# A change to a kernel

A Trainium2 kernel in Tile. Each change is traced through the code before it is run; then its result is given, and at the end why.

## The inputs

From the reference program:

~~~python
D_MODEL = 2048
BATCH = 1
SEQ = 256
DEPTH = 2
MIX_WIDTH = D_MODEL
ATTN_WIDTH = MIX_WIDTH // 2
RWKV_WIDTH = MIX_WIDTH - ATTN_WIDTH
HEAD_DIM = 64
ATTN_HEADS = ATTN_WIDTH // HEAD_DIM
ATTN_KV_HEADS = 4
ATTN_GROUP = ATTN_HEADS // ATTN_KV_HEADS
KV_WIDTH = ATTN_KV_HEADS * HEAD_DIM
WINDOW = 128
ATTN_BLOCK = WINDOW
ROPE_THETA = 10000.0
RWKV_HEAD = 64
RWKV_HEADS = RWKV_WIDTH // RWKV_HEAD
DECAY_LORA = max(32, int(round(1.8 * RWKV_WIDTH ** 0.5 / 32)) * 32)
AAA_LORA = max(32, int(round(1.8 * RWKV_WIDTH ** 0.5 / 32)) * 32)
MV_LORA = max(32, int(round(1.3 * RWKV_WIDTH ** 0.5 / 32)) * 32)
GATE_LORA = max(32, int(round(0.6 * RWKV_WIDTH ** 0.8 / 32)) * 32)
RWKV_GN_EPS = 64e-5
FFN_HIDDEN = -(-8 * D_MODEL // (3 * 256)) * 256
LN_EPS = 1e-5
N_MOD = 6
DEEPNORM_ALPHA = (2.0 * DEPTH) ** 0.25
DEEPNORM_BETA = (8.0 * DEPTH) ** -0.25
ATTN_COLS = ATTN_WIDTH + 2 * KV_WIDTH
RWKV_COLS = 3 * RWKV_WIDTH + DECAY_LORA + AAA_LORA + GATE_LORA
~~~

The reference program's inputs, by name, type and shape:

~~~text
x: float32 [1, 256, 2048]
c: float32 [1, 2048]
positions: int32 [1, 256]
w_ada: float32 [2, 2048, 12288]
b_ada: float32 [2, 12288]
w_in: float32 [2, 2048, 4896]
attn_sinks: float32 [2, 16]
rwkv_mu: float32 [2, 3360]
rwkv_w0: float32 [2, 1024]
rwkv_w2: float32 [2, 64, 1024]
rwkv_a0: float32 [2, 1024]
rwkv_a2: float32 [2, 64, 1024]
rwkv_g2: float32 [2, 160, 1024]
rwkv_k_k: float32 [2, 1024]
rwkv_k_a: float32 [2, 1024]
rwkv_r_k: float32 [2, 16, 64]
rwkv_gn_w: float32 [2, 1024]
rwkv_gn_b: float32 [2, 1024]
rwkv_v0: float32 [1, 1024]
rwkv_v1: float32 [1, 1024, 32]
rwkv_v2: float32 [1, 32, 1024]
w_out: float32 [2, 2048, 2048]
ln1_w: float32 [2, 2048]
ln1_b: float32 [2, 2048]
w_gate_up: float32 [2, 2048, 11264]
w_down: float32 [2, 5632, 2048]
ln2_w: float32 [2, 2048]
ln2_b: float32 [2, 2048]
~~~

## The kernel

This version passes the check below. Parts that the changes do not touch are left out, as marked.

~~~python
import math
from contextlib import ExitStack
import concourse.bass as bass
import concourse.tile as tile
from concourse import mybir
from concourse.masks import make_identity
from concourse._compat import with_exitstack
F32 = mybir.dt.float32
F32R = mybir.dt.float32r
I32 = mybir.dt.int32
AF = mybir.ActivationFunctionType
ALU = mybir.AluOpType
AX = mybir.AxisListType
PSUM = bass.MemoryType.PSUM
DRAM = bass.MemoryType.DRAM
P = 128
D = 2048
T = 256
L = 2
KT = D // P
F = 5632
N_IN = 4896
AW = 1024
KVW = 256
RW = 1024
NPAIR = 8
CH = 64
NCH = T // CH
R0 = AW + 2 * KVW
LORA0 = R0 + 3 * RW
THETA = 10000.0
GN_EPS = 64e-5
LN_EPS = 1e-5
ALPHA = (2.0 * L) ** 0.25
DECAY = math.exp(-0.5)
NEG = -3.0e38
TWO_PI = 2.0 * math.pi
@with_exitstack
def hybrid_trunk_kernel(
    ctx: ExitStack,
    tc: tile.TileContext,
# ... lines 42 to 45 left out
):
    nc = tc.nc
    V, S, G, PE = nc.vector, nc.scalar, nc.gpsimd, nc.tensor
    dma = nc.sync.dma_start
    const = ctx.enter_context(tc.tile_pool(name="const", bufs=1))
    lhsp = ctx.enter_context(tc.tile_pool(name="lhsp", bufs=17))
    wp = ctx.enter_context(tc.tile_pool(name="wp", bufs=2))
    adap = ctx.enter_context(tc.tile_pool(name="adap", bufs=1))
    acc_ps = ctx.enter_context(tc.tile_pool(name="acc_ps", bufs=4, space=PSUM))
    ps = ctx.enter_context(tc.tile_pool(name="ps", bufs=4, space=PSUM))
    dram = ctx.enter_context(tc.tile_pool(name="dram", bufs=1, space=DRAM))
    def bank(name="mb"):
        return ps.tile([P, 512], F32, tag="mb", name=name)
    ident = const.tile([P, P], F32, name="ident")
    make_identity(nc, ident)
    bones = const.tile([P, P], F32, name="bones")
# ... lines 62 to 64 left out
    cent = const.tile([P, P], F32, name="cent")
    V.scalar_tensor_tensor(cent, bones, -1.0 / 64, ident, ALU.mult, ALU.add)
    rmask = const.tile([P, T], F32, name="rmask")
    V.memset(rmask, 1.0)
    V.memset(rmask.rearrange("p (c s) -> p c s", s=CH)[:, :, 0:1], 0.0)
    amask = const.tile([P, P], F32, name="amask")
    G.memset(amask, 1.0)
    for r0, c0, cmp in ((64, 0, ALU.is_gt), (0, 64, ALU.is_ge), (64, 64, ALU.is_ge)):
        blk = amask[r0:r0 + 64, c0:c0 + 64]
        G.affine_select(out=blk, in_=blk, pattern=[[1, 64]], compare_op=cmp, fill=0.0,
                        base=0, channel_multiplier=-1)
    G.memset(amask[0:64, 0:64], 0.0)
    wmask = const.tile([P, 2, P], F32, name="wmask")
    G.memset(wmask, 0.0)
    G.affine_select(out=wmask[:, 0, :], in_=wmask[:, 0, :], pattern=[[1, P]],
                    compare_op=ALU.is_gt, fill=NEG, base=0, channel_multiplier=-1)
    G.affine_select(out=wmask[:, 1, :], in_=wmask[:, 1, :], pattern=[[-1, P]],
                    compare_op=ALU.is_ge, fill=NEG, base=0, channel_multiplier=1)
    tinit = const.tile([P, 8, 32], F32, name="tinit")
# ... lines 84 to 86 left out
        G.affine_select(out=blk, in_=blk, pattern=[[-4, 8], [1, 32]], compare_op=ALU.is_equal,
                        fill=0.0, base=-q, channel_multiplier=0)
    mhalf = const.tile([P, 8], F32, name="mhalf")
    G.memset(mhalf, -0.5)
    PC = {}
    par = [const.tile([P, 2, P], F32, name=f"par{l}") for l in range(L)]
    DN = 27 + 8 * 6
    der = [const.tile([P, DN], F32, name=f"der{l}") for l in range(L)]
    mods = [const.tile([P, 6 * KT], F32, name=f"mods{l}") for l in range(L)]
    nsink = [const.tile([P, 16], F32, name=f"nsink{l}") for l in range(L)]
    with tc.tile_pool(name="setup", bufs=1) as sp:
        for l in range(L):
            prow = sp.tile([P, 2, P], F32, tag="prow", name=f"prow{l}")
# ... lines 100 to 122 left out
            V.tensor_copy(par[l].rearrange("p a b -> p (a b)"), pt[:, 0:2 * P])
    def prm(l, nm, i, n=1):
        o = PC[nm] + i
        return par[l][:, o // P, o % P:o % P + n]
    DO = {"omu": 0, "w0h": 27, "a0h": 35, "kah": 43, "okah": 51, "v0h": 59, "kkh": 67}
    def drv(l, nm, i, n=1):
        return der[l][:, DO[nm] + i:DO[nm] + i + n]
    for l in range(L):
# ... lines 131 to 139 left out
    cond = const.tile([P, KT], F32, name="cond")
    dma(cond, c.rearrange("b (p j) -> (b p) j", j=KT))
    S.activation(cond, cond, AF.Silu)
    cosk = const.tile([P, 2, 32], F32, name="cosk")
    sink_ = const.tile([P, 2, 32], F32, name="sink_")
    cosq = const.tile([P, 2, 32], F32, name="cosq")
    sinq = const.tile([P, 2, 32], F32, name="sinq")
    with tc.tile_pool(name="rope", bufs=1) as rp:
        import numpy as np
        inv = (np.float32(THETA) ** (-np.arange(0, 64, 2, dtype=np.float32) / np.float32(64))).astype(np.float32)
        invt = rp.tile([P, 32], F32, name="invt")
        for i in range(32):
            G.memset(invt[:, i:i + 1], float(inv[i]))
        posi = rp.tile([P, 2], I32, name="posi")
        dma(posi, positions.rearrange("b (t p) -> p (b t)", p=P), allow_slow_non_contiguous=True)
        posf = rp.tile([P, 2], F32, name="posf")
        V.tensor_copy(posf, posi)
        ang = rp.tile([P, 2, 32], F32, name="ang")
        for t in range(2):
            V.tensor_scalar_mul(ang[:, t, :], invt, posf[:, t:t + 1])
        kf = rp.tile([P, 2, 32], F32, name="kf")
# ... lines 161 to 166 left out
        for cc in (c1, c2, c3):
            V.scalar_tensor_tensor(ang, kf, -cc, ang, ALU.mult, ALU.add)
        lim = 3.1415925
        rc = rp.tile([P, 2, 32], F32, name="rc")
        V.tensor_scalar_add(rc, ang, math.pi / 2)
        wrap = rp.tile([P, 2, 32], F32, name="wrap")
# ... lines 173 to 180 left out
    def ada_steps(l, mod, half):
        src = w_ada[l].rearrange("(p j) n -> p j n", j=KT)
        n0 = mod * D + half * 1024
        acc = adap.tile([P, 1024], F32, tag="aacc", name="aacc")
        for j in range(KT):
            t = adap.tile([P, 1024], F32, tag="ast", name="ast", bufs=3)
            dma(t, src[:, j, n0:n0 + 1024])
            if j == 0:
                V.tensor_scalar_mul(acc, t, cond[:, 0:1])
            else:
                V.scalar_tensor_tensor(acc, t, cond[:, j:j + 1], acc, ALU.mult, ALU.add)
            yield
        col = mod * KT + half * 8
        for q in range(2):
            b = bank()
            for i in range(4):
                PE.transpose(b[:, i * P:(i + 1) * P], acc[:, (4 * q + i) * P:(4 * q + i + 1) * P], ident)
            V.reduce_sum(mods[l][:, col + 4 * q:col + 4 * q + 4], b.rearrange("p (i k) -> p i k", k=P), axis=AX.X)
        m = mods[l][:, col:col + 8]
        V.scalar_tensor_tensor(m, m, 1.0 if mod in (1, 4) else 0.0, prm(l, "b_ada", col, 8), ALU.add, ALU.add)
        yield
    def ada_all(units):
        for u in units:
            yield from ada_steps(*u)
    def halves(l, *ms):
        return [(l, m, h) for m in ms for h in (0, 1)]
    for _ in ada_all([(0, 1, 0), (0, 0, 0), (0, 1, 1), (0, 0, 1)]):
        pass
    ada_rest = ada_all(halves(0, 2, 4, 3, 5) + halves(1, 1, 0, 2, 4, 3, 5))
    def pump(n=1):
        for _ in range(n):
            next(ada_rest, None)
    def md(l, mod, kt, n=1):
        return mods[l][:, mod * KT + kt:mod * KT + kt + n]
    def split_lhs(name="lh"):
        return lhsp.tile([P, 2, T], F32R, tag="lhs", name=name)
    def make_u(pool, xt, scale, bias):
        us = []
        for k2 in range(KT // 2):
            b = bank().rearrange("p (k t) -> p k t", k=2)
            for i in range(2):
                for t in range(2):
                    PE.transpose(b[:, i, t * P:(t + 1) * P], xt[t][:, (2 * k2 + i) * P:(2 * k2 + i + 1) * P], ident)
            for i in range(2):
                kt = 2 * k2 + i
                uf = pool.tile([P, T], F32, tag="uf", name="uf", bufs=2)
                S.activation(uf, b[:, i, :], AF.Identity, bias=bias(kt), scale=scale(kt))
                u = split_lhs("u")
                V.tensor_copy(u[:, 0, :], uf)
                V.tensor_tensor(u[:, 1, :], uf, u[:, 0, :].bitcast(F32), ALU.subtract)
                us.append(u)
        return us
    def stream(srcs, W, kts, lhs, pieces, banks, first=True, last=True, pump_every=1):
        nk = max(1, 2048 // W)
        nk = 1 << (nk.bit_length() - 1)
        no = max(1, 1024 // W)
        n = len(kts)
        for i0 in range(0, n, nk):
            m = min(nk, n - i0)
            raw = wp.tile([P, 2048], F32, tag="raw", name="raw", bufs=3)
            rv = raw[:, 0:m * W].rearrange("p (k w) -> p k w", w=W)
            for dst, src in srcs(rv, kts[i0], m):
                dma(dst, src)
            for o0 in range(0, m, no):
                mo = min(no, m - o0)
                hi = wp.tile([P, 1024], F32R, tag="hi", name="hi", bufs=3)
                lo = wp.tile([P, 1024], F32R, tag="lo", name="lo", bufs=2)
                fl = raw[:, o0 * W:(o0 + mo) * W]
                S.copy(hi[:, 0:mo * W], fl)
                V.tensor_tensor(lo[:, 0:mo * W], fl, hi[:, 0:mo * W].bitcast(F32), ALU.subtract)
                for o in range(mo):
                    i = i0 + o0 + o
                    lt = lhs[i]
                    st, sp_ = first and i == 0, last and i == n - 1
                    for t in range(2):
                        xh, xl = lt[:, 0, t * P:(t + 1) * P], lt[:, 1, t * P:(t + 1) * P]
                        for q, (c0, w) in enumerate(pieces):
                            bt = banks[t][q][:, 0:w]
                            PE.matmul(bt, lhsT=xh, rhs=hi[:, o * W + c0:o * W + c0 + w], start=st, stop=False)
                            PE.matmul(bt, lhsT=xh, rhs=lo[:, o * W + c0:o * W + c0 + w], start=False, stop=False)
                        for q, (c0, w) in enumerate(pieces):
                            bt = banks[t][q][:, 0:w]
                            PE.matmul(bt, lhsT=xl, rhs=hi[:, o * W + c0:o * W + c0 + w], start=False, stop=sp_)
                pump(pump_every)
    def acc_banks(n):
        return [[acc_ps.tile([P, 512], F32, tag="acc", name="acc") for _ in range(n)] for _ in range(2)]
    def cols(w, c0, width):
        wv = w.rearrange("(k p) n -> p k n", p=P)
        def f(rv, k0, m):
            return [(rv, wv[:, k0:k0 + m, c0:c0 + width])]
        return f
    yd = dram.tile([L, NPAIR, P, T], F32, name="yd")
    vfirst = dram.tile([NPAIR, P, T], F32, name="vfirst")
    x1d = dram.tile([2, P, D], F32, name="x1d")
    def shift_mix(l, xs, src, ci, rows=P):
        S.activation(xs, src, AF.Copy, scale=drv(l, "omu", ci)[0:rows])
        V.scalar_tensor_tensor(xs[:, 1:T], src[:, 0:T - 1], prm(l, "mu", ci)[0:rows], xs[:, 1:T], ALU.mult, ALU.add)
    def split_y(y):
        yl = split_lhs("yl")
        S.copy(yl[:, 0, :], y)
        V.tensor_tensor(yl[:, 1, :], y, yl[:, 0, :].bitcast(F32), ALU.subtract)
        return yl
    def mixer(l, us, mixp, env):
        ys = [None] * KT
        pb = mixp
        pa_cm = tc.tile_pool(name=f"pre{l}", bufs=1, reuse_waits="tile")
        pa = pa_cm.__enter__()
        bk = acc_banks(1)
        stream(cols(w_in[l], LORA0, 288), 288, list(range(KT)), us, [(0, 288)], bk)
        stl = [pa.tile([P, 512], F32, tag="stg", name="stg", bufs=2) for _ in range(2)]
        for t in range(2):
            S.copy(stl[t][:, 0:288], bk[t][0][:, 0:288])
        xwa = pa.tile([P, T], F32, name="xwa")
        gda = pb.tile([P, T], F32, name="gda")
        gdb = pb.tile([32, T], F32, name="gdb")
        twd = pa.tile([P, T], F32, name="twd")
# ... lines 297 to 308 left out
        vx = pa.tile([P, NPAIR, CH + T], F32, name="vx")
# ... lines 310 to 312 left out
        for q in range(2):
            stv = [pa.tile([P, 512], F32, tag="stg", name="stg", bufs=2) for _ in range(2)]
# ... lines 315 to 327 left out
        if l > 0:
            v1t = pa.tile([P, NPAIR, 32], F32, name="v1t")
            dma(v1t, rwkv_v1[l - 1].rearrange("(q p) n -> p q n", p=P))
            hv = twd[64:96, :]
            b = bank()
            for p in range(NPAIR):
                PE.matmul(b[64:96, 0:T], lhsT=v1t[:, p, :], rhs=vx[:, p, CH:], start=(p == 0), stop=(p == NPAIR - 1))
            S.copy(hv, b[64:96, 0:T])
            for p2 in range(4):
                b = bank()
                v2t = pa.tile([P, T], F32, tag="w2a2", name="v2t", bufs=2)
                dma(v2t[64:96, :], rwkv_v2[l - 1, :, p2 * T:(p2 + 1) * T])
                for i in range(2):
                    p = 2 * p2 + i
                    PE.matmul(b[:, i * T:(i + 1) * T], lhsT=v2t[64:96, i * P:(i + 1) * P], rhs=hv, start=True, stop=True)
                for i in range(2):
                    p = 2 * p2 + i
                    gt = pa.tile([P, T], F32, tag="t_tha", name="gt", bufs=2)
                    S.activation(gt, b[:, i * T:(i + 1) * T], AF.Tanh, scale=0.5, bias=drv(l, "v0h", p))
                    vf = pa.tile([P, T], F32, tag="t_e2", name="vf", bufs=2)
                    dma(vf, vfirst[p])
                    V.tensor_sub(vf, vf, vx[:, p, CH:])
                    V.scalar_tensor_tensor(vf, gt, 1.0, vf, ALU.add, ALU.mult)
                    V.scalar_tensor_tensor(vx[:, p, CH:], vf, 0.5, vx[:, p, CH:], ALU.mult, ALU.add)
        wrk = w_in[l][:, R0:R0 + 2 * RW].rearrange("(k p) (s n) -> p k s n", p=P, s=2)
        deferred = []
        for g in range(4):
            gsl = slice(g * T, (g + 1) * T)
            w2a2 = pa.tile([P, T], F32, tag="w2a2", name="w2a2", bufs=2)
            dma(w2a2[0:64, :], rwkv_w2[l, :, gsl])
            dma(w2a2[64:128, :], rwkv_a2[l, :, gsl])
            g2a = pb.tile([P, T], F32, tag="g2a", name="g2a", bufs=2)
            dma(g2a, rwkv_g2[l, 0:P, gsl])
            g2b = pb.tile([32, T], F32, tag="g2b", name="g2b", bufs=1)
            dma(g2b, rwkv_g2[l, P:P + 32, gsl])
            bk = acc_banks(1)
            def rk_cols(rv, k0, m, g=g):
                return [(rv[:, :, s * 256:(s + 1) * 256], wrk[:, k0:k0 + m, s, g * 256:(g + 1) * 256]) for s in range(2)]
            stream(rk_cols, 512, list(range(KT)), us, [(0, 512)], bk)
            stg = [pa.tile([P, 512], F32, tag="stg", name="stg", bufs=2) for _ in range(2)]
            for t in range(2):
                S.copy(stg[t][:, 0:512], bk[t][0])
            zb, ab, ssb, bnb = bank("zb"), bank("ab"), None, None
            for i in range(2):
                p = 2 * g + i
                PE.matmul(zb[:, i * T:(i + 1) * T], lhsT=w2a2[0:64, i * P:(i + 1) * P], rhs=twd[0:64, :], start=True, stop=True)
            for i in range(2):
                p = 2 * g + i
                PE.matmul(ab[:, i * T:(i + 1) * T], lhsT=w2a2[64:128, i * P:(i + 1) * P], rhs=xwa[64:128, :],
                          start=True, stop=True)
            st = {}
            nscr = dram.tile([2, 2, NCH, 2, 32, 32], F32, tag="nscr", name="nscr", bufs=2)
            tscr = dram.tile([2, 2, NCH, 2, 32, 32], F32, tag="tscr", name="tscr", bufs=2)
            for i in range(2):
# ... lines 382 to 387 left out
                xr = pa.tile([P, T], F32, tag="t_xr", name="xr", bufs=2)
                xk = pa.tile([P, T], F32, tag="t_xk", name="xk", bufs=2)
                shift_mix(l, xk, tb[:, T:2 * T], 8 + p)
                shift_mix(l, xr, tb[:, 0:T], p)
                lw = pa.tile([P, T], F32, tag="t_s", name="lw", bufs=3)
                S.activation(lw, zb[:, i * T:(i + 1) * T], AF.Tanh, scale=0.5, bias=drv(l, "w0h", p))
                tha = pa.tile([P, T], F32, tag="t_tha", name="tha", bufs=2)
                S.activation(tha, ab[:, i * T:(i + 1) * T], AF.Tanh, scale=0.5, bias=drv(l, "a0h", p))
                V.tensor_scalar(lw, lw, -0.5 * DECAY, -0.5 * DECAY, ALU.mult, ALU.add)
                V.tensor_tensor_scan(lw, rmask, lw, 0.0, ALU.mult, ALU.add)
                lwv = lw.rearrange("p (c s) -> p c s", s=CH)
                e1 = pb.tile([P, NCH, CH + 1], F32, tag="e1", name="e1", bufs=3)
                V.memset(e1[:, :, 0:1], 1.0)
                S.activation(e1[:, :, 1:CH + 1], lwv, AF.Exp)
                e2 = pa.tile([P, T], F32, tag="t_e2", name="e2", bufs=2)
                S.activation(e2, lw, AF.Exp, scale=-1.0)
                e2v = e2.rearrange("p (c s) -> p c s", s=CH)
                kkn = pa.tile([P, T], F32, tag="t_kkn", name="kkn", bufs=2)
# ... lines 406 to 410 left out
                rs = pb.tile([64, NCH, 2], F32, tag="rs", name="rs", bufs=4)
                rsf = rs.rearrange("p c h -> p (c h)")
                V.tensor_scalar_max(rsf, ssb[0:64, 0:2 * NCH], 1e-24)
                V.reciprocal(rsf, rsf)
                xkv = xk.rearrange("p (c s) -> p c s", s=CH)
                ar = pb.tile([P, NCH, 2 * CH], F32, tag="ar", name="ar", bufs=3)
                bkc = pa.tile([P, NCH, 2 * CH], F32, tag="bkc", name="bkc", bufs=2)
                V.scalar_tensor_tensor(ar[:, :, 0:CH], xkv, drv(l, "kkh", p), e1[:, :, 0:CH], ALU.mult, ALU.mult)
                kb2 = pa.tile([P, T], F32, tag="t_kkn", name="kb2", bufs=2)
                V.tensor_scalar(kb2, tha, prm(l, "k_k", p), prm(l, "k_k", p), ALU.mult, ALU.add)
                V.tensor_mul(kb2, kb2, xk)
                V.tensor_mul(bkc[:, :, 0:CH], kb2.rearrange("p (c s) -> p c s", s=CH), e2v)
                kp = pa.tile([P, T], F32, tag="t_s", name="kp", bufs=3)
                V.tensor_scalar(kp, tha, drv(l, "kah", p), drv(l, "okah", p), ALU.mult, ALU.add)
                V.tensor_mul(kp, kp, xk)
                V.tensor_mul(bkc[:, :, CH:], kp.rearrange("p (c s) -> p c s", s=CH), e2v)
                V.tensor_mul(ar[:, :, CH:], xr.rearrange("p (c s) -> p c s", s=CH), e1[:, :, 1:CH + 1])
                am, nn = [], []
                for h in range(2):
                    hs = slice(64 * h, 64 * h + 64)
                    aa = bank("aa")
                    for cc in range(NCH):
                        PE.matmul(aa[:, cc * P:(cc + 1) * P], lhsT=bkc[hs, cc, :], rhs=ar[hs, cc, :], start=True, stop=True)
                    aav = aa.rearrange("p (c s) -> p c s", s=P)
                    n_ = pb.tile([64, NCH, CH], F32, tag="nn", name="nn", bufs=4)
                    V.tensor_mul(n_, aav[0:64, :, 0:CH], rs[:, :, h:h + 1].to_broadcast([64, NCH, CH]))
                    a_ = pb.tile([P, NCH, P], F32, tag=f"am{h}", name="am", bufs=3)
                    V.tensor_mul(a_, aav, amask.unsqueeze(1).to_broadcast([P, NCH, P]))
                    for b_ in range(2):
                        dma(nscr[i, h, :, b_].rearrange("c s t -> s c t"),
                            n_[32 * b_:32 * b_ + 32, :, 32 * b_:32 * b_ + 32])
                    am.append(a_)
                    nn.append(n_)
                V.scalar_tensor_tensor(xr, xr, prm(l, "r_k", p), kp, ALU.mult, ALU.mult)
                bnb = bank("bnb")
                PE.matmul(bnb[:, 0:T], lhsT=bones, rhs=xr, start=True, stop=True)
                bv = pb.tile([P, T], F32, tag="bv", name="bv", bufs=3)
                V.tensor_mul(bv, bnb[:, 0:T], vx[:, p, CH:])
                V.tensor_mul(bkc, bkc, e1[:, :, CH:CH + 1].to_broadcast([P, NCH, P]))
                kb = bank("kb")
                for cc in range(NCH):
                    PE.transpose(kb[:, cc * P:(cc + 1) * P], bkc[:, cc, :], ident)
                bkt = pb.tile([P, NCH, P], F32, tag="bkt", name="bkt", bufs=3)
                S.copy(bkt.rearrange("p c s -> p (c s)"), kb)
                vb = bank("vb")
                for cc in range(NCH):
                    PE.matmul(vb[:, cc * P:(cc + 1) * P], lhsT=vx[:, p, cc * CH:cc * CH + P], rhs=cent,
                              start=True, stop=True)
                uv = pb.tile([P, NCH, P], F32, tag="uv", name="uv", bufs=3)
                S.copy(uv.rearrange("p c s -> p (c s)"), vb)
                st[i] = dict(ar=ar, e1=e1, am=am, nn=nn, bv=bv, bkt=bkt, uv=uv, rs=rs, p=p)
            if g == 3:
                pa_cm.__exit__(None, None, None)
            nb = pb.tile([P, 32, 32], F32, tag="nb", name="nb", bufs=1)
            ns = nscr.rearrange("a h c b s t -> (a h c b) (s t)")
            for q in range(4):
                dma(nb[32 * q:32 * q + 32].rearrange("p s t -> p (s t)"), ns)
            tt = pb.tile([P, 8, 32], F32, tag="ttl", name="ttl", bufs=1)
            G.tensor_copy(tt, tinit)
            for s in range(31):
                cm, w = s // 4 + 1, 31 - s
                tmp = pb.tile([P, 8, 31], F32, tag="tmp", name="tmp", bufs=1)
                V.tensor_tensor(tmp[:, 0:cm, 0:w], nb[:, s:s + 1, s + 1:].to_broadcast([P, cm, w]),
                                tt[:, 0:cm, s:s + 1].to_broadcast([P, cm, w]), ALU.mult)
                V.tensor_add(tt[:, 0:cm, s + 1:], tt[:, 0:cm, s + 1:], tmp[:, 0:cm, 0:w])
            tv = tscr.rearrange("a h c b (k q) t -> q (a h c b) k t", q=4)
            for q in range(4):
                dma(tv[q], tt[32 * q:32 * q + 32])
            for i in range(2):
                tm = pb.tile([64, 2 * NCH, CH], F32, tag="tm", name="tm", bufs=2)
                G.memset(tm[32:64, :, 0:32], 0.0)
                for b_ in range(2):
                    dma(tm[32 * b_:32 * b_ + 32, :, 32 * b_:32 * b_ + 32],
                        tscr[i, :, :, b_].rearrange("h c s t -> s (h c) t"))
                t1 = pb.tile([32, 2 * NCH, 32], F32, tag="t1", name="t1", bufs=1)
                V.transpose(t1, tm[0:32, :, 0:32])
                m1 = bank("m1")
                for h in range(2):
                    for cc in range(NCH):
                        e = h * NCH + cc
                        PE.matmul(m1[32:64, e * 32:(e + 1) * 32], lhsT=st[i]["nn"][h][0:32, cc, 32:64], rhs=t1[:, e, :],
                                  start=True, stop=True)
                m1s = pb.tile([64, 2 * NCH, 32], F32, tag="m1s", name="m1s", bufs=1)
                V.tensor_copy(m1s[32:64].rearrange("p e s -> p (e s)"), m1[32:64, 0:T])
                m2 = bank("m2")
                for e in range(2 * NCH):
                    PE.matmul(m2[0:32, e * 32:(e + 1) * 32], lhsT=m1s[32:64, e, :], rhs=tm[32:64, e, 32:64],
                              start=True, stop=True)
                V.tensor_copy(tm[0:32, :, 32:64], m2[0:32, 0:T].rearrange("p (e s) -> p e s", s=32))
                st[i]["tm"] = tm
            os_ = pb.tile([P, 2, 2 * P], F32, tag="os", name="os_", bufs=1)
            sb = [None, None]
            for cc in range(NCH):
                xb = bank("xb")
# ... lines 505 to 513 left out
                xs = pb.tile([64, 2 * P], F32, tag="xs", name="xs", bufs=2)
# ... lines 515 to 522 left out
                    V.tensor_mul(st[i]["uv"][0:64, cc, :].rearrange("p (h s) -> p h s", s=CH),
                                 ub[0:64, i * P:(i + 1) * P].rearrange("p (h s) -> p h s", s=CH),
                                 st[i]["rs"][:, cc, :].unsqueeze(2).to_broadcast([64, 2, CH]))
# ... lines 526 to 545 left out
                if cc < NCH - 1:
                    for i in range(2):
                        s_ = st[i]
                        el = s_["e1"][:, cc, CH:CH + 1]
                        sn = pb.tile([P, P], F32, tag=f"st{i}", name="sn", bufs=2)
                        if cc > 0:
                            se = pb.tile([P, P], F32, tag=f"se{i}", name="se", bufs=1)
# ... lines 553 to 561 left out
            gb = bank("gb")
            for i in range(2):
                p = 2 * g + i
                PE.matmul(gb[:, i * T:(i + 1) * T], lhsT=g2a[:, i * P:(i + 1) * P], rhs=gda, start=True, stop=False)
                PE.matmul(gb[:, i * T:(i + 1) * T], lhsT=g2b[:, i * P:(i + 1) * P], rhs=gdb, start=False, stop=True)
            osf = os_.rearrange("p c n -> p (c n)")
            sq = pb.tile([P, 4 * P], F32, tag="sq", name="sq", bufs=1)
            S.activation(sq, osf, AF.Square)
            vr = pb.tile([P, 8], F32, tag="vr", name="vr", bufs=1)
# ... lines 571 to 580 left out
            for i in range(2):
                p = 2 * g + i
                yt = pb.tile([P, T], F32, tag="yt", name="yt", bufs=2)
                y = yt
                S.activation(y, oc[:, i * T:(i + 1) * T], AF.Identity, scale=prm(l, "gn_w", p), bias=prm(l, "gn_b", p))
                V.tensor_add(y, y, st[i]["bv"])
                V.tensor_mul(y, y, gb[:, i * T:(i + 1) * T])
                if g < 3:
# ... lines 589 to 591 left out
        with tc.tile_pool(name=f"att{l}", bufs=1, reuse_waits="tile") as pt:
            qT = pt.tile([P, NPAIR, T], F32, name="qT")
            kT = pt.tile([P, 4, T], F32, name="kT")
            vt = pt.tile([P, 2, KVW], F32, name="vt")
            wa = w_in[l].rearrange("(k p) n -> p k n", p=P)
            def a_cols(rv, k0, m):
                return [(rv[:, :, 0:512], wa[:, k0:k0 + m, AW:AW + 512]), (rv[:, :, 512:1024], wa[:, k0:k0 + m, 0:512])]
            def rope(src, dst, nh, cs, sn, t, dup):
                n = nh * 64
                a = pt.tile([P, 512], F32, tag="ra", name="ra", bufs=1)
                b = pt.tile([P, 512], F32, tag="rb", name="rb", bufs=1)
# ... lines 603 to 612 left out
            def do_q(banks_q, q0):
                qr = [pt.tile([P, 512], F32, tag="qr", name="qr", bufs=2) for _ in range(2)]
                for t in range(2):
                    rope(banks_q[t], qr[t].rearrange("p (h u d) -> p h u d", u=1, d=64), 8, cosq, sinq, t, 1)
                for i2 in range(2):
                    b = bank()
                    for i in range(2):
                        for t in range(2):
                            PE.transpose(b[:, i * T + t * P:i * T + (t + 1) * P],
                                         qr[t][:, (2 * i2 + i) * P:(2 * i2 + i + 1) * P], ident)
                    S.copy(qT[:, q0 + 2 * i2:q0 + 2 * i2 + 2, :].rearrange("p a t -> p (a t)"), b)
            bk = acc_banks(2)
            stream(a_cols, 1024, list(range(KT)), us, [(0, 512), (512, 512)], bk)
            kr = [pt.tile([P, 512], F32, tag="qr", name="kr", bufs=2) for _ in range(2)]
# ... lines 627 to 640 left out
            for kv in range(4):
                mx = pt.tile([P, 8], F32, tag="mx", name="mx", bufs=2)
                pp = {}
                sb_ = {}
                for par_ in range(2):
# ... lines 646 to 654 left out
                    for n in (1, 0):
                        w = P * (n + 1)
                        for j in range(2):
                            pr = pt.tile([P, w], F32, tag=f"pr{n}", name="pr", bufs=5)
# ... lines 659 to 663 left out
                nm = pt.tile([P, 8], F32, tag="nm", name="nm", bufs=2)
                es = pt.tile([P, 8], F32, tag="es", name="es", bufs=2)
                den = pt.tile([P, 8], F32, tag="den", name="den", bufs=2)
# ... lines 667 to 682 left out
                for h in range(4):
# ... lines 684 to 687 left out
                    pts[h] = pt.tile([P, 3 * P], F32, tag="pts", name="pts", bufs=3)
# ... lines 689 to 702 left out
            for p in range(6):
                yf = pt.tile([P, T], F32, tag="yf", name="yf", bufs=1)
                dma(yf, yd[l, p])
                ys[8 + p] = split_y(yf)
        return ys
    def bcast_row(dst, l, mod):
        for q in range(4):
            b = bank()
            for i in range(4):
                PE.matmul(b[:, i * P:(i + 1) * P], lhsT=md(l, mod, 4 * q + i).to_broadcast([P, P]), rhs=ident,
                          start=True, stop=True)
            S.copy(dst[:, q * 512:(q + 1) * 512], b)
    def norm_stats(fp, z, t):
        stt = fp.tile([P, 4, 6], F32, tag="bst", name="bst", bufs=2)
        for q in range(4):
            V.bn_stats(stt[:, q, :], z[:, t, q * 512:(q + 1) * 512])
        mv = fp.tile([P, 2], F32, tag="bmv", name="bmv", bufs=2)
        V.bn_aggr(mv, stt.rearrange("p a b -> p (a b)"))
        rs = fp.tile([P, 2], F32, tag="brs", name="brs", bufs=2)
# ... lines 722 to 727 left out
    def ab_cols(fp, l, wn, bn_, l2, scm, shm):
        a = fp.tile([P, KT], F32, tag="aco", name="aco", bufs=1)
        b = fp.tile([P, KT], F32, tag="bco", name="bco", bufs=1)
        V.tensor_mul(a, prm(l, wn, 0, KT), md(l2, scm, 0, KT))
        V.tensor_mul(b, prm(l, bn_, 0, KT), md(l2, scm, 0, KT))
        V.tensor_add(b, b, md(l2, shm, 0, KT))
        return a, b
    def channel(l, ys, fp):
        z = fp.tile([P, 2, D], F32, name="z")
        gtb = fp.tile([P, D], F32, tag="gt", name="gtb")
        bcast_row(gtb, l, 2)
        for n in range(2):
            bk = acc_banks(2)
            stream(cols(w_out[l], n * 1024, 1024), 1024, list(range(KT)), ys, [(0, 512), (512, 512)], bk)
            for t in range(2):
                for q in range(2):
                    o = n * 1024 + q * 512
                    xt = fp.tile([P, 512], F32, tag="xres", name="xres", bufs=2)
# ... lines 746 to 756 left out
        lw = fp.tile([P, D], F32, tag="lnw", name="lnw", bufs=2)
        dma(lw, ln1_w[l:l + 1, :].to_broadcast([P, D]))
        lb = fp.tile([P, D], F32, tag="lnw", name="lnb", bufs=2)
# ... lines 760 to 766 left out
        gtf = fp.tile([P, D], F32, tag="gt", name="gtf")
        wg = w_gate_up[l].rearrange("(k p) (s n) -> p k s n", p=P, s=2)
        first = True
        for lo_g, hi_g in ((0, 6), (6, 11)):
            hts = []
            for f in range(lo_g, hi_g):
                def gu(rv, k0, m, f=f):
                    return [(rv[:, :, s * 512:(s + 1) * 512], wg[:, k0:k0 + m, s, f * 512:(f + 1) * 512]) for s in range(2)]
                bk = acc_banks(2)
                stream(gu, 1024, list(range(KT)), us, [(0, 512), (512, 512)], bk)
                hh = []
                for t in range(2):
                    sg = fp.tile([P, 512], F32, tag="sg", name="sg", bufs=2)
# ... lines 780 to 782 left out
                for k2 in range(2):
# ... lines 784 to 788 left out
                    ht = fp.tile([P, 2, 2 * T], F32R, tag="ht", name="ht", bufs=12)
# ... lines 790 to 795 left out
            for n in range(2):
# ... lines 797 to 799 left out
                for t in range(2):
                    for q in range(2):
                        o = n * 1024 + q * 512
                        zq = z[:, t, o:o + 512]
                        tp = fp.tile([P, 512], F32, tag="xres", name="tp", bufs=2)
# ... lines 805 to 809 left out
        lw = fp.tile([P, D], F32, tag="lnw", name="lnw", bufs=2)
        dma(lw, ln2_w[l:l + 1, :].to_broadcast([P, D]))
        lb = fp.tile([P, D], F32, tag="lnw", name="lnb", bufs=2)
# ... lines 813 to 828 left out
    with tc.tile_pool(name="xin", bufs=1) as xp:
        xt = xp.tile([P, 2, D], F32, name="xt")
        dma(xt, x[0].rearrange("(t p) d -> p t d", p=P))
        us = make_u(xp, [xt[:, 0, :], xt[:, 1, :]], lambda kt: md(0, 1, kt), lambda kt: md(0, 0, kt))
    for l in range(L):
        with tc.tile_pool(name=f"mix{l}", bufs=1, reuse_waits="tile") as mp:
            ys = mixer(l, us, mp, None)
        with tc.tile_pool(name=f"ffn{l}", bufs=1, reuse_waits="tile") as fp:
            us = channel(l, ys, fp)
_INS = ["x", "c", "positions", "w_ada", "b_ada", "w_in", "attn_sinks", "rwkv_mu", "rwkv_w0", "rwkv_w2",
        "rwkv_a0", "rwkv_a2", "rwkv_g2", "rwkv_k_k", "rwkv_k_a", "rwkv_r_k", "rwkv_gn_w", "rwkv_gn_b",
        "rwkv_v0", "rwkv_v1", "rwkv_v2", "w_out", "ln1_w", "ln1_b", "w_gate_up", "w_down", "ln2_w", "ln2_b"]
_OUTS = [((1, T, D), "float32")]
def kernel(**inputs):
# ... lines 843 to 849 left out
    for name in _INS:
        a = _np.ascontiguousarray(inputs[name])
        arrays[f"in_{name}_dram"] = a
        args.append(nc.dram_tensor(f"in_{name}_dram", a.shape, _mybir.dt.from_np(a.dtype), kind="ExternalInput").ap())
    for i, (shape, dtype) in enumerate(_OUTS):
        dt = _mybir.dt.from_np(_np.dtype(dtype))
        args.append(nc.dram_tensor(f"out_{i}_dram", shape, dt, kind="ExternalOutput").ap())
# ... lines 857 to 862 left out
~~~

## The check

Each version is built for the chip and then run in the instruction-level simulator with its race detector on. The run must end, and the outputs must be finite and agree with the reference within bounds. A version can fail by a data race, a semaphore race, a deadlock, NaN or inf, wrong values, a read of memory that it has not written, or a refusal by the build. The simulator fills memory that was never written with NaN and refuses most reads of bytes that still belong to an earlier tile. Tile gives a tile its slot at its first write; tiles of one tag take their slots in the order in which the code first writes them, while other ready work may be reordered; a deadlock over slots is found when the kernel is built. The race detector takes semaphore waits and drains, with what follows from them, as order. Queue order serves between TensorE's matmuls and transposes, except in the row-tile case below; on another engine it does not order a compute instruction's write after an earlier compute instruction's read, whatever the distance. It also counts as data races, when nothing orders them, two engines on one PSUM bank and 32-partition quadrant, reads included; two matmuls from different row tiles of one tiling mode into one bank and quadrant; and two Pool instructions in which different Q7 cores both read or both write the same 16 partitions, the cores being counted from each operand's start partition. A wait on an engine's compute instruction covers its earlier compute instructions. Most reads of SBUF or PSUM bytes last written under another tensor's name are refused, padding included.

## Change 1, to the kernel above

~~~diff
--- before.py
+++ after.py
@@ -183,7 +183,7 @@
         n0 = mod * D + half * 1024
         acc = adap.tile([P, 1024], F32, tag="aacc", name="aacc")
         for j in range(KT):
-            t = adap.tile([P, 1024], F32, tag="ast", name="ast", bufs=3)
+            t = adap.tile([P, 1024], F32, tag="ast", name="ast", bufs=2)
             dma(t, src[:, j, n0:n0 + 1024])
             if j == 0:
                 V.tensor_scalar_mul(acc, t, cond[:, 0:1])
@@ -199,16 +199,25 @@
         m = mods[l][:, col:col + 8]
         V.scalar_tensor_tensor(m, m, 1.0 if mod in (1, 4) else 0.0, prm(l, "b_ada", col, 8), ALU.add, ALU.add)
         yield
+    done = set()
     def ada_all(units):
         for u in units:
             yield from ada_steps(*u)
+            done.add(u)
+    def need(l, *ms):
+        for m in ms:
+            while (l, m, 0) not in done or (l, m, 1) not in done:
+                next(ada_rest)
     def halves(l, *ms):
         return [(l, m, h) for m in ms for h in (0, 1)]
     for _ in ada_all([(0, 1, 0), (0, 0, 0), (0, 1, 1), (0, 0, 1)]):
         pass
     ada_rest = ada_all(halves(0, 2, 4, 3, 5) + halves(1, 1, 0, 2, 4, 3, 5))
-    def pump(n=1):
-        for _ in range(n):
+    pace = [0.0, 0.0]
+    def pump():
+        pace[1] += pace[0]
+        while pace[1] >= 1.0:
+            pace[1] -= 1.0
             next(ada_rest, None)
     def md(l, mod, kt, n=1):
         return mods[l][:, mod * KT + kt:mod * KT + kt + n]
@@ -230,38 +239,32 @@
                 V.tensor_tensor(u[:, 1, :], uf, u[:, 0, :].bitcast(F32), ALU.subtract)
                 us.append(u)
         return us
-    def stream(srcs, W, kts, lhs, pieces, banks, first=True, last=True, pump_every=1):
-        nk = max(1, 2048 // W)
-        nk = 1 << (nk.bit_length() - 1)
+    def stream(srcs, W, kts, lhs, pieces, banks, first=True, last=True):
         no = max(1, 1024 // W)
         n = len(kts)
-        for i0 in range(0, n, nk):
-            m = min(nk, n - i0)
-            raw = wp.tile([P, 2048], F32, tag="raw", name="raw", bufs=3)
-            rv = raw[:, 0:m * W].rearrange("p (k w) -> p k w", w=W)
-            for dst, src in srcs(rv, kts[i0], m):
+        for i0 in range(0, n, no):
+            m = min(no, n - i0)
+            raw = wp.tile([P, 1024], F32, tag="raw", name="raw", bufs=5)
+            for dst, src in srcs(raw[:, 0:m * W].rearrange("p (k w) -> p k w", w=W), kts[i0], m):
                 dma(dst, src)
-            for o0 in range(0, m, no):
-                mo = min(no, m - o0)
-                hi = wp.tile([P, 1024], F32R, tag="hi", name="hi", bufs=3)
-                lo = wp.tile([P, 1024], F32R, tag="lo", name="lo", bufs=2)
-                fl = raw[:, o0 * W:(o0 + mo) * W]
-                S.copy(hi[:, 0:mo * W], fl)
-                V.tensor_tensor(lo[:, 0:mo * W], fl, hi[:, 0:mo * W].bitcast(F32), ALU.subtract)
-                for o in range(mo):
-                    i = i0 + o0 + o
-                    lt = lhs[i]
-                    st, sp_ = first and i == 0, last and i == n - 1
-                    for t in range(2):
-                        xh, xl = lt[:, 0, t * P:(t + 1) * P], lt[:, 1, t * P:(t + 1) * P]
-                        for q, (c0, w) in enumerate(pieces):
-                            bt = banks[t][q][:, 0:w]
-                            PE.matmul(bt, lhsT=xh, rhs=hi[:, o * W + c0:o * W + c0 + w], start=st, stop=False)
-                            PE.matmul(bt, lhsT=xh, rhs=lo[:, o * W + c0:o * W + c0 + w], start=False, stop=False)
-                        for q, (c0, w) in enumerate(pieces):
-                            bt = banks[t][q][:, 0:w]
-                            PE.matmul(bt, lhsT=xl, rhs=hi[:, o * W + c0:o * W + c0 + w], start=False, stop=sp_)
-                pump(pump_every)
+            hi = wp.tile([P, 1024], F32R, tag="hi", name="hi", bufs=3)
+            lo = wp.tile([P, 1024], F32R, tag="lo", name="lo", bufs=2)
+            fl = raw[:, 0:m * W]
+            S.copy(hi[:, 0:m * W], fl)
+            V.tensor_tensor(lo[:, 0:m * W], fl, hi[:, 0:m * W].bitcast(F32), ALU.subtract)
+            for o in range(m):
+                lt = lhs[i0 + o]
+                st, sp_ = first and i0 + o == 0, last and i0 + o == n - 1
+                for t in range(2):
+                    xh, xl = lt[:, 0, t * P:(t + 1) * P], lt[:, 1, t * P:(t + 1) * P]
+                    for q, (c0, w) in enumerate(pieces):
+                        bt = banks[t][q][:, 0:w]
+                        PE.matmul(bt, lhsT=xh, rhs=hi[:, o * W + c0:o * W + c0 + w], start=st, stop=False)
+                        PE.matmul(bt, lhsT=xh, rhs=lo[:, o * W + c0:o * W + c0 + w], start=False, stop=False)
+                    for q, (c0, w) in enumerate(pieces):
+                        bt = banks[t][q][:, 0:w]
+                        PE.matmul(bt, lhsT=xl, rhs=hi[:, o * W + c0:o * W + c0 + w], start=False, stop=sp_)
+            pump()
     def acc_banks(n):
         return [[acc_ps.tile([P, 512], F32, tag="acc", name="acc") for _ in range(n)] for _ in range(2)]
     def cols(w, c0, width):
@@ -326,7 +329,7 @@
                     if l == 0:
                         dma(vfirst[p], vx[:, p, CH:])
         if l > 0:
-            v1t = pa.tile([P, NPAIR, 32], F32, name="v1t")
+            v1t = pa.tile([P, NPAIR, 32], F32, tag="w2a2", name="v1t", bufs=1)
             dma(v1t, rwkv_v1[l - 1].rearrange("(q p) n -> p q n", p=P))
             hv = twd[64:96, :]
             b = bank()
@@ -335,7 +338,7 @@
             S.copy(hv, b[64:96, 0:T])
             for p2 in range(4):
                 b = bank()
-                v2t = pa.tile([P, T], F32, tag="w2a2", name="v2t", bufs=2)
+                v2t = pa.tile([P, T], F32, tag="w2a2", name="v2t", bufs=1)
                 dma(v2t[64:96, :], rwkv_v2[l - 1, :, p2 * T:(p2 + 1) * T])
                 for i in range(2):
                     p = 2 * p2 + i
@@ -350,24 +353,21 @@
                     V.scalar_tensor_tensor(vf, gt, 1.0, vf, ALU.add, ALU.mult)
                     V.scalar_tensor_tensor(vx[:, p, CH:], vf, 0.5, vx[:, p, CH:], ALU.mult, ALU.add)
         wrk = w_in[l][:, R0:R0 + 2 * RW].rearrange("(k p) (s n) -> p k s n", p=P, s=2)
-        deferred = []
-        for g in range(4):
-            gsl = slice(g * T, (g + 1) * T)
-            w2a2 = pa.tile([P, T], F32, tag="w2a2", name="w2a2", bufs=2)
-            dma(w2a2[0:64, :], rwkv_w2[l, :, gsl])
-            dma(w2a2[64:128, :], rwkv_a2[l, :, gsl])
-            g2a = pb.tile([P, T], F32, tag="g2a", name="g2a", bufs=2)
-            dma(g2a, rwkv_g2[l, 0:P, gsl])
-            g2b = pb.tile([32, T], F32, tag="g2b", name="g2b", bufs=1)
-            dma(g2b, rwkv_g2[l, P:P + 32, gsl])
+        def project(g):
             bk = acc_banks(1)
-            def rk_cols(rv, k0, m, g=g):
+            def rk_cols(rv, k0, m):
                 return [(rv[:, :, s * 256:(s + 1) * 256], wrk[:, k0:k0 + m, s, g * 256:(g + 1) * 256]) for s in range(2)]
             stream(rk_cols, 512, list(range(KT)), us, [(0, 512)], bk)
             stg = [pa.tile([P, 512], F32, tag="stg", name="stg", bufs=2) for _ in range(2)]
             for t in range(2):
                 S.copy(stg[t][:, 0:512], bk[t][0])
-            zb, ab, ssb, bnb = bank("zb"), bank("ab"), None, None
+            return stg
+        def prepare(g, stg):
+            gsl = slice(g * T, (g + 1) * T)
+            w2a2 = pa.tile([P, T], F32, tag="w2a2", name="w2a2", bufs=1)
+            dma(w2a2[0:64, :], rwkv_w2[l, :, gsl])
+            dma(w2a2[64:128, :], rwkv_a2[l, :, gsl])
+            zb, ab = bank("zb"), bank("ab")
             for i in range(2):
                 p = 2 * g + i
                 PE.matmul(zb[:, i * T:(i + 1) * T], lhsT=w2a2[0:64, i * P:(i + 1) * P], rhs=twd[0:64, :], start=True, stop=True)
@@ -376,8 +376,7 @@
                 PE.matmul(ab[:, i * T:(i + 1) * T], lhsT=w2a2[64:128, i * P:(i + 1) * P], rhs=xwa[64:128, :],
                           start=True, stop=True)
             st = {}
-            nscr = dram.tile([2, 2, NCH, 2, 32, 32], F32, tag="nscr", name="nscr", bufs=2)
-            tscr = dram.tile([2, 2, NCH, 2, 32, 32], F32, tag="tscr", name="tscr", bufs=2)
+            nscr = dram.tile([2, 2, NCH, CH, CH], F32, tag="nscr", name="nscr", bufs=3)
             for i in range(2):
                 p = 2 * g + i
                 tb = bank("tb")
@@ -396,9 +395,11 @@
                 V.tensor_scalar(lw, lw, -0.5 * DECAY, -0.5 * DECAY, ALU.mult, ALU.add)
                 V.tensor_tensor_scan(lw, rmask, lw, 0.0, ALU.mult, ALU.add)
                 lwv = lw.rearrange("p (c s) -> p c s", s=CH)
-                e1 = pb.tile([P, NCH, CH + 1], F32, tag="e1", name="e1", bufs=3)
+                e1 = pa.tile([P, NCH, CH + 1], F32, tag="e1", name="e1", bufs=2)
                 V.memset(e1[:, :, 0:1], 1.0)
                 S.activation(e1[:, :, 1:CH + 1], lwv, AF.Exp)
+                el = pb.tile([P, NCH, 1], F32, tag="el", name="el", bufs=4)
+                G.tensor_copy(el, e1[:, :, CH:CH + 1])
                 e2 = pa.tile([P, T], F32, tag="t_e2", name="e2", bufs=2)
                 S.activation(e2, lw, AF.Exp, scale=-1.0)
                 e2v = e2.rearrange("p (c s) -> p c s", s=CH)
@@ -413,7 +414,7 @@
                 V.tensor_scalar_max(rsf, ssb[0:64, 0:2 * NCH], 1e-24)
                 V.reciprocal(rsf, rsf)
                 xkv = xk.rearrange("p (c s) -> p c s", s=CH)
-                ar = pb.tile([P, NCH, 2 * CH], F32, tag="ar", name="ar", bufs=3)
+                ar = pb.tile([P, NCH, 2 * CH], F32, tag="ar", name="ar", bufs=4)
                 bkc = pa.tile([P, NCH, 2 * CH], F32, tag="bkc", name="bkc", bufs=2)
                 V.scalar_tensor_tensor(ar[:, :, 0:CH], xkv, drv(l, "kkh", p), e1[:, :, 0:CH], ALU.mult, ALU.mult)
                 kb2 = pa.tile([P, T], F32, tag="t_kkn", name="kb2", bufs=2)
@@ -425,46 +426,48 @@
                 V.tensor_mul(kp, kp, xk)
                 V.tensor_mul(bkc[:, :, CH:], kp.rearrange("p (c s) -> p c s", s=CH), e2v)
                 V.tensor_mul(ar[:, :, CH:], xr.rearrange("p (c s) -> p c s", s=CH), e1[:, :, 1:CH + 1])
-                am, nn = [], []
+                am = []
                 for h in range(2):
                     hs = slice(64 * h, 64 * h + 64)
                     aa = bank("aa")
                     for cc in range(NCH):
                         PE.matmul(aa[:, cc * P:(cc + 1) * P], lhsT=bkc[hs, cc, :], rhs=ar[hs, cc, :], start=True, stop=True)
                     aav = aa.rearrange("p (c s) -> p c s", s=P)
-                    n_ = pb.tile([64, NCH, CH], F32, tag="nn", name="nn", bufs=4)
+                    n_ = pa.tile([64, NCH, CH], F32, tag="nn", name="nn", bufs=2)
                     V.tensor_mul(n_, aav[0:64, :, 0:CH], rs[:, :, h:h + 1].to_broadcast([64, NCH, CH]))
-                    a_ = pb.tile([P, NCH, P], F32, tag=f"am{h}", name="am", bufs=3)
+                    a_ = pb.tile([P, NCH, P], F32, tag=f"am{h}", name="am", bufs=4)
                     V.tensor_mul(a_, aav, amask.unsqueeze(1).to_broadcast([P, NCH, P]))
-                    for b_ in range(2):
-                        dma(nscr[i, h, :, b_].rearrange("c s t -> s c t"),
-                            n_[32 * b_:32 * b_ + 32, :, 32 * b_:32 * b_ + 32])
+                    dma(nscr[i, h].rearrange("c s t -> s c t"), n_)
                     am.append(a_)
-                    nn.append(n_)
                 V.scalar_tensor_tensor(xr, xr, prm(l, "r_k", p), kp, ALU.mult, ALU.mult)
                 bnb = bank("bnb")
                 PE.matmul(bnb[:, 0:T], lhsT=bones, rhs=xr, start=True, stop=True)
-                bv = pb.tile([P, T], F32, tag="bv", name="bv", bufs=3)
+                bv = pb.tile([P, T], F32, tag="bv", name="bv", bufs=4)
                 V.tensor_mul(bv, bnb[:, 0:T], vx[:, p, CH:])
                 V.tensor_mul(bkc, bkc, e1[:, :, CH:CH + 1].to_broadcast([P, NCH, P]))
                 kb = bank("kb")
                 for cc in range(NCH):
                     PE.transpose(kb[:, cc * P:(cc + 1) * P], bkc[:, cc, :], ident)
-                bkt = pb.tile([P, NCH, P], F32, tag="bkt", name="bkt", bufs=3)
+                bkt = pb.tile([P, NCH, P], F32, tag="bkt", name="bkt", bufs=4)
                 S.copy(bkt.rearrange("p c s -> p (c s)"), kb)
                 vb = bank("vb")
                 for cc in range(NCH):
                     PE.matmul(vb[:, cc * P:(cc + 1) * P], lhsT=vx[:, p, cc * CH:cc * CH + P], rhs=cent,
                               start=True, stop=True)
-                uv = pb.tile([P, NCH, P], F32, tag="uv", name="uv", bufs=3)
+                uv = pb.tile([P, NCH, P], F32, tag="uv", name="uv", bufs=4)
                 S.copy(uv.rearrange("p c s -> p (c s)"), vb)
-                st[i] = dict(ar=ar, e1=e1, am=am, nn=nn, bv=bv, bkt=bkt, uv=uv, rs=rs, p=p)
-            if g == 3:
-                pa_cm.__exit__(None, None, None)
+                st[i] = dict(ar=ar, el=el, am=am, bv=bv, bkt=bkt, uv=uv, rs=rs, p=p)
+            return st, nscr
+        def invert(g, st, nscr):
             nb = pb.tile([P, 32, 32], F32, tag="nb", name="nb", bufs=1)
-            ns = nscr.rearrange("a h c b s t -> (a h c b) (s t)")
+            ns = nscr.rearrange("a h c s t -> (a h c) s t")
             for q in range(4):
-                dma(nb[32 * q:32 * q + 32].rearrange("p s t -> p (s t)"), ns)
+                for b_ in range(2):
+                    o = 32 * q + 16 * b_
+                    dma(nb[o:o + 16], ns[:, 32 * b_:32 * b_ + 32, 32 * b_:32 * b_ + 32])
+            nn = pb.tile([32, 4 * NCH, 32], F32, tag="nno", name="nno", bufs=1)
+            dma(nn, ns[:, 0:32, 32:64].rearrange("e s t -> s e t"))
+            tscr = dram.tile([2, 2, 2, NCH, 32, 32], F32, tag="tscr", name="tscr", bufs=2)
             tt = pb.tile([P, 8, 32], F32, tag="ttl", name="ttl", bufs=1)
             G.tensor_copy(tt, tinit)
             for s in range(31):
@@ -473,24 +476,24 @@
                 V.tensor_tensor(tmp[:, 0:cm, 0:w], nb[:, s:s + 1, s + 1:].to_broadcast([P, cm, w]),
                                 tt[:, 0:cm, s:s + 1].to_broadcast([P, cm, w]), ALU.mult)
                 V.tensor_add(tt[:, 0:cm, s + 1:], tt[:, 0:cm, s + 1:], tmp[:, 0:cm, 0:w])
-            tv = tscr.rearrange("a h c b (k q) t -> q (a h c b) k t", q=4)
+            tv = tscr.rearrange("b a h c (k q) t -> q (b a h c) k t", q=4)
             for q in range(4):
                 dma(tv[q], tt[32 * q:32 * q + 32])
             for i in range(2):
-                tm = pb.tile([64, 2 * NCH, CH], F32, tag="tm", name="tm", bufs=2)
+                tm = pb.tile([64, 2 * NCH, CH], F32, tag=f"tm{i}", name="tm", bufs=1)
                 G.memset(tm[32:64, :, 0:32], 0.0)
                 for b_ in range(2):
                     dma(tm[32 * b_:32 * b_ + 32, :, 32 * b_:32 * b_ + 32],
-                        tscr[i, :, :, b_].rearrange("h c s t -> s (h c) t"))
-                t1 = pb.tile([32, 2 * NCH, 32], F32, tag="t1", name="t1", bufs=1)
+                        tscr[b_, i].rearrange("h c s t -> s (h c) t"))
+                m1s = pb.tile([64, 2 * NCH, 32], F32, tag="m1s", name="m1s", bufs=1)
+                t1 = m1s[0:32]
                 V.transpose(t1, tm[0:32, :, 0:32])
                 m1 = bank("m1")
                 for h in range(2):
                     for cc in range(NCH):
                         e = h * NCH + cc
-                        PE.matmul(m1[32:64, e * 32:(e + 1) * 32], lhsT=st[i]["nn"][h][0:32, cc, 32:64], rhs=t1[:, e, :],
+                        PE.matmul(m1[32:64, e * 32:(e + 1) * 32], lhsT=nn[:, (2 * i + h) * NCH + cc, :], rhs=t1[:, e, :],
                                   start=True, stop=True)
-                m1s = pb.tile([64, 2 * NCH, 32], F32, tag="m1s", name="m1s", bufs=1)
                 V.tensor_copy(m1s[32:64].rearrange("p e s -> p (e s)"), m1[32:64, 0:T])
                 m2 = bank("m2")
                 for e in range(2 * NCH):
@@ -498,6 +501,7 @@
                               start=True, stop=True)
                 V.tensor_copy(tm[0:32, :, 32:64], m2[0:32, 0:T].rearrange("p (e s) -> p e s", s=32))
                 st[i]["tm"] = tm
+        def recur(g, st):
             os_ = pb.tile([P, 2, 2 * P], F32, tag="os", name="os_", bufs=1)
             sb = [None, None]
             for cc in range(NCH):
@@ -546,7 +550,7 @@
                 if cc < NCH - 1:
                     for i in range(2):
                         s_ = st[i]
-                        el = s_["e1"][:, cc, CH:CH + 1]
+                        el = s_["el"][:, cc, :]
                         sn = pb.tile([P, P], F32, tag=f"st{i}", name="sn", bufs=2)
                         if cc > 0:
                             se = pb.tile([P, P], F32, tag=f"se{i}", name="se", bufs=1)
@@ -559,6 +563,11 @@
                             else:
                                 V.tensor_copy(sn[hs, hs], db[hs, i * CH:(i + 1) * CH])
                         sb[i] = sn
+            gsl = slice(g * T, (g + 1) * T)
+            g2a = pb.tile([P, T], F32, tag="g2a", name="g2a", bufs=1)
+            dma(g2a, rwkv_g2[l, 0:P, gsl])
+            g2b = pb.tile([32, T], F32, tag="g2b", name="g2b", bufs=1)
+            dma(g2b, rwkv_g2[l, P:P + 32, gsl])
             gb = bank("gb")
             for i in range(2):
                 p = 2 * g + i
@@ -580,7 +589,7 @@
                                  sq[:, (2 * c2 + i) * P:(2 * c2 + i + 1) * P], ident)
             for i in range(2):
                 p = 2 * g + i
-                yt = pb.tile([P, T], F32, tag="yt", name="yt", bufs=2)
+                yt = pb.tile([P, T], F32, tag="yt", name="yt", bufs=1)
                 y = yt
                 S.activation(y, oc[:, i * T:(i + 1) * T], AF.Identity, scale=prm(l, "gn_w", p), bias=prm(l, "gn_b", p))
                 V.tensor_add(y, y, st[i]["bv"])
@@ -589,6 +598,16 @@
                     dma(yd[l, p], y)
                 else:
                     ys[8 + p] = split_y(y)
+        sts = []
+        for g in range(4):
+            stg = project(g)
+            sts.append(prepare(g, stg))
+            if g == 3:
+                pa_cm.__exit__(None, None, None)
+            invert(g, *sts[g])
+            if g > 0:
+                recur(g - 1, sts[g - 1][0])
+        recur(3, sts[3][0])
         with tc.tile_pool(name=f"att{l}", bufs=1, reuse_waits="tile") as pt:
             qT = pt.tile([P, NPAIR, T], F32, name="qT")
             kT = pt.tile([P, 4, T], F32, name="kT")
@@ -831,6 +850,7 @@
         dma(xt, x[0].rearrange("(t p) d -> p t d", p=P))
         us = make_u(xp, [xt[:, 0, :], xt[:, 1, :]], lambda kt: md(0, 1, kt), lambda kt: md(0, 0, kt))
     for l in range(L):
+        pace[0] = 1.0
         with tc.tile_pool(name=f"mix{l}", bufs=1, reuse_waits="tile") as mp:
             ys = mixer(l, us, mp, None)
         with tc.tile_pool(name=f"ffn{l}", bufs=1, reuse_waits="tile") as fp:
~~~

### Trace

1. The diff, hunk by hunk.
 - `ast` bufs 3 to 2.
 - `done` and `need` are added; `pump` is paced by `pace`.
 - `stream`: `raw` [P,2048]x3 becomes [P,1024]x5, one conversion per load.
 - `v1t`, `v2t`, `w2a2` share tag `w2a2`, one slot.
 - The loop body splits into `project`, `prepare`, `invert`, `recur`.
 - `nscr` holds whole 64x64 blocks, bufs 3.
 - `e1` and `n_` move to `pa`; `el` is new, 4 slots.
 - `ar`, `am0`, `am1`, `bv`, `bkt`, `uv` go to 4 slots.
 - `nb` loads by `b_`; `nno` is new; `tscr` is reordered.
 - `tm` goes from tag `tm` with 2 slots to `tm0` and `tm1` with 1 each; `t1` becomes part of `m1s`.
 - `g2a` and `yt` get 1 slot; a driver loop runs `recur(g - 1)` after `invert(g)`.
 - `pace[0] = 1.0` is set per layer.

2. `pump` and the modulations. W=288 now makes 6 trips (i0 = 0, 3, ..., 15) where the old loop made 8; W=512 makes 8 and W=1024 makes 16. Is `mods` filled before it is read, given that `need` is never called? The printed layer-0 mixer streams give 6 + 32 + 16 = 54 steps. `bcast_row(gtb, l, 2)` needs two units of 17 steps, 34. `w_out` adds 32, giving 86, and the omitted v stream and second q stream appear to add about 24, giving 110 against 102 for mods 4 and 3. The exact count rests on omitted calls, but it is only two steps below the old one. No failure follows from the printed lines.

3. `stream` slices. At W=288 the last trip has i0=15, m=1, and `fl = raw[:, 0:m * W]` reads 288 columns, exactly those DMAed. At W=1024, m=1 fills all 1024. Each `lhs[i0 + o]` is the former index. `start` still falls only on i0+o=0 of each bank, so the Trainium skill's zero-region rule meets the same group order. Closed.

4. Tag `w2a2`, one slot. `v1t` is 8*32 = 256 floats, the same as [P,T]. Its readers, the eight matmuls, precede `v2t`'s first DMA, and each `v2t` is read by two matmuls before the next. `w2a2` is written on 0:64 and 64:128 before its reads. Closed by program order.

5. `nscr` and `nb`. `dma(nscr[i, h].rearrange("c s t -> s c t"), n_)` matches [64,4,64], and `V.tensor_mul(n_, ...)` writes all of it. The view `ns` has 16 rows e = 8i+4h+c. For q=0, b_=0 partitions 0:16 are filled; b_=1 fills 16:32; q=3, b_=1 fills 112:128. All 128 are covered.

6. `tscr` follows the same order: `"b a h c (k q) t -> q (b a h c) k t"` gives 32 rows of 16b+e, matching `tt[32 * q:32 * q + 32]`. The read `tscr[b_, i]` restores h, c, s, t. `nn[:, (2 * i + h) * NCH + cc, :]` is e = 8i+4h+cc with s in 0:32 and t in 32:64, the old block. Values agree.

7. `t1 = m1s[0:32]`. The transpose writes partitions 0:32; the PSUM copy writes 32:64; the m2 matmuls read 32:64. Halves are disjoint, and each half is written before its read. `el` is an SBUF to SBUF Pool copy of [P,4,1], legal for GpSimd, and it is written after `S.activation(e1[:, :, 1:CH + 1], ...)`. Closed.

8. Space. `raw` gives back 4 KiB and `ast` 4 KiB. `pb` grows by roughly 3.5 KiB (`ar` 2, `am` 4, `bv` 1, `bkt` 2, `uv` 2, `nno` 2, `el` half a KiB at most, less `e1` 3, `nn` 4, `g2a`, `yt` and `t1` 1 each); `pa` grows by about 2. The total does not rise.

9. Slot lives across the new pipeline. Code order is prepare(0), invert(0), project(1), prepare(1), invert(1), recur(0), prepare(2), and so on. `ar` makes two tiles per g; g=0 and g=1 occupy 4 slots, and g=2 comes after recur(0) released two. `bv`, `bkt`, `uv`, `rs`, `el` and each `am{h}` work the same way. `e1`, `bkc`, `n_` die inside `prepare`. `nb`, `nno`, `ttl`, `m1s` die inside `invert`.

10. `tm` remains. `tm = pb.tile([64, 2 * NCH, CH], F32, tag=f"tm{i}", name="tm", bufs=1)` is first written by `G.memset(tm[32:64, :, 0:32], 0.0)`, and `st[i]["tm"] = tm` carries it past `invert`. The lines of `recur` that read it lie in the omitted part of the chunk loop (505 to 545). The entry has no other purpose, since nothing printed reads it after that assignment. Per g the lives now run from invert(g) to recur(g), with invert(g+1) between. Two generations need two slots per `tm{i}`; there is one.

11. Can reordering rescue it, by running recur(0) before the memset of g=1? The memset for g=1, i=0 waits for g=0's `tm0` to be released, that is, for recur(0)'s reads. Those reads are TensorE work into banks such as `xb = bank("xb")`, and every bank comes from `ps.tile([P, 512], F32, tag="mb", name=name)`. Tiles of one tag are first written in code order.

12. In invert(1), i=0, `m1 = bank("m1")` precedes recur(0)'s `xb`. The first write of `m1` is a matmul with rhs `t1`, and `V.transpose(t1, tm[0:32, :, 0:32])` reads the g=1 `tm`. So `xb` waits behind `m1`, `m1` behind the transpose, the transpose behind the g=1 `tm`, whose slot waits behind recur(0), which starts with `xb`. The loop closes.

13. Does the old code show a way out? There, tag `tm` had 2 slots, both filled by one g, and the recurrence of that g ran before the next g's `tm`. The new order removes that release; the two one-slot tags keep the same total of 2 while the need is 4. A spare bank among the four of `ps` does not help, because the first-write order within `mb` still binds.

14. After the finding. The `pa` exit at g==3 follows prepare(3), and `invert` and `recur` read no `pa` tile in the printed lines, since off-diagonal blocks come from `nno`. `g2a` with 1 slot is loaded and read inside `recur`. `yt` with 1 slot is consumed by its DMA or `split_y` before the next.

15. Weighing. Values, shapes and space hold where printed. The `tm{i}` cycle arises at g=1 in layer 0 on every schedule that honours tag order, and it is found while slots are assigned at build. Its one unseen link is that `recur` reads `tm` into a `mb` bank, which the saved entry makes nearly certain. The forecast is a deadlock.

Verdict before the run: it deadlocks (chance of passing: 5 in 100).

### Result

The version deadlocked.

~~~text
DeadlockException: Deadlock detected!
Tile tm_2231 (needed by I-2232, InstMemset from kernel.py::484) is waiting for a slot of tag 'tm0' of pool 'mix0' (bufs=1); all of that tag's slots are held by tm_1693.
Tile tm_2257 (needed by I-2258, InstMemset from kernel.py::484) is waiting for a slot of tag 'tm1' of pool 'mix0' (bufs=1); all of that tag's slots are held by tm_1719.
Tile sn_2391 (needed by I-2394, InstMemset from kernel.py::560) is waiting for a slot of tag 'st0' of pool 'mix0' (bufs=2); all of that tag's slots are held by sn_2309, sn_2348.
Tile sn_2398 (needed by I-2401, InstMemset from kernel.py::560) is waiting for a slot of tag 'st1' of pool 'mix0' (bufs=2); all of that tag's slots are held by sn_2314, sn_2355.
Tile g2a_3133 (needed by I-3134, InstDMACopy from kernel.py::568) is waiting for a slot of tag 'g2a' (without tag= or offset=, a tile's tag is its name) of pool 'mix0' (bufs=1); all of that tag's slots are held by g2a_2429.
Tile g2b_3135 (needed by I-3136, InstDMACopy from kernel.py::570) is waiting for a slot of tag 'g2b' (without tag= or offset=, a tile's tag is its name) of pool 'mix0' (bufs=1); all of that tag's slots are held by g2b_2431.
Tile w2a2_3357 (needed by I-3358, InstDMACopy from kernel.py::368) is waiting for a slot of tag 'w2a2' (without tag= or offset=, a tile's tag is its name) of pool 'pre0' (bufs=1); all of that tag's slots are held by w2a2_2642.
Tile stg_3353 (needed by I-3355, InstTensorCopy from kernel.py::363) is waiting for a slot of tag 'stg' (without tag= or offset=, a tile's tag is its name) of pool 'pre0' (bufs=2); all of that tag's slots are held by stg_2638, stg_2639.
Tile acc_4069 (needed by I-4084, InstMatmult from kernel.py::262) is waiting for a slot of tag 'acc' (without tag= or offset=, a tile's tag is its name) of pool 'acc_ps' (bufs=4); all of that tag's slots are held by acc_3164, acc_3165, acc_4067, acc_4068.
[cut]
~~~

## Trying a fix

Steps 10 to 12 found it: `tm_2231` and `tm_2257`, waiting on `tm0` and `tm1`, are g=1's tiles, and `tm_1693` and `tm_1719` are g=0's. Two generations need two slots per tag; `nno` can share `sq`'s slot to pay part of the space.

~~~diff
--- before.py
+++ after.py
@@ -466,5 +466,5 @@
                     o = 32 * q + 16 * b_
                     dma(nb[o:o + 16], ns[:, 32 * b_:32 * b_ + 32, 32 * b_:32 * b_ + 32])
-            nn = pb.tile([32, 4 * NCH, 32], F32, tag="nno", name="nno", bufs=1)
+            nn = pb.tile([32, 4 * NCH, 32], F32, tag="sq", name="nno", bufs=1)
             dma(nn, ns[:, 0:32, 32:64].rearrange("e s t -> s e t"))
             tscr = dram.tile([2, 2, 2, NCH, 32, 32], F32, tag="tscr", name="tscr", bufs=2)
@@ -481,5 +481,5 @@
                 dma(tv[q], tt[32 * q:32 * q + 32])
             for i in range(2):
-                tm = pb.tile([64, 2 * NCH, CH], F32, tag=f"tm{i}", name="tm", bufs=1)
+                tm = pb.tile([64, 2 * NCH, CH], F32, tag=f"tm{i}", name="tm", bufs=2)
                 G.memset(tm[32:64, :, 0:32], 0.0)
                 for b_ in range(2):
~~~

Two slots hold both generations until `recur(g - 1)` ends. They add 4096 bytes per partition; by the printed tiles the failing total is about 209824 and the passing kernel's 212800, so doubling alone would exceed 208 KiB. Sharing returns 2048: about 211872. `nno` dies inside `invert`, and `sq` likely before `recur` ends, so their lives alternate in code order. Left-out lines and faults after slot assignment remain the risk. Chance of passing: 85 in 100.

The patched version passed the check.

The run confirms that two slots per `tm{i}` end the deadlock and that the layout fits; it was not run on a chip. The patch cures the fault and keeps `invert(g)` ahead of `recur(g - 1)`. It gives up some freedom: `sq` and `nno` now wait for each other's readers. No run tested that sharing alone, and that `sq` dies inside `recur` rests partly on left-out lines.

## Why change 1 failed

The given rule is that tiles of one tag are first written in code order; and a tile keeps its slot until its last use, read or write. A tile carried from one stage to a later one therefore needs a slot for each generation live at once, unless the next generation's first write can be put off until the last reader has run; here the order of `mb` rules that out. Before the change, the recurrence of one g stood in code order before the next g's `tm`, so the two slots of tag `tm` were enough.

On a chip. The build stops while the instructions are being ordered, so no program exists and nothing reaches a chip.

The trace in hindsight. The forecast was right. Step 10 decided it by the lives of `tm`, and steps 11 and 12 showed why reordering gives no escape.

Step 11's "every bank comes from `ps.tile`" holds for the calls of `bank`, `xb` and `m1` among them; `acc_banks` takes its tiles from `acc_ps` under tag `acc`, outside this cycle.

Step 8's "`pa` grows by about 2" holds for l=1 only. For l=0 no `v1t` exists, so `e1` and `nn` add about 4 KiB, the lost `w2a2` slot takes 1, and the growth is about 3; the total still falls.

Step 10 inferred the `tm` reads in left-out lines, and step 2 guessed the v and second q streams. The message confirms that the old `tm` tiles still held both slots, and the patched version passed once each tag had a second one.

To carry over. When a loop is pipelined so that one generation's producer precedes the previous generation's consumer, count the slots of each tile passed between them. Then check whether a shared tag, here `mb`, or a dependence forces the producer's first write ahead of the consumer that would free the slot.
